# A change to a kernel

A Trainium2 kernel in Tile for eight cores. Each change is traced through the code before it is run; then its result is given, and at the end why.

## The inputs

From the reference program:

~~~python
D_MODEL = 1024
BATCH = 1
SEQ = 1024
DEPTH = 1
SSD_EXPAND = 2
D_INNER = SSD_EXPAND * D_MODEL
SSD_HEAD_DIM = 64
SSD_HEADS = D_INNER // SSD_HEAD_DIM
SSD_GROUPS = 4
SSD_HEADS_PER_GROUP = SSD_HEADS // SSD_GROUPS
SSD_STATE = 128
SSD_CONV = 4
SSD_CHUNK = 128
SSD_CONV_DIM = D_INNER + 2 * SSD_GROUPS * SSD_STATE
MLA_HEADS = 16
MLA_Q_LORA = 256
MLA_KV_LORA = 128
MLA_NOPE = 64
MLA_ROPE = 32
MLA_QK_DIM = MLA_NOPE + MLA_ROPE
MLA_V_DIM = 64
MLA_WIDTH = MLA_HEADS * MLA_V_DIM
ROPE_THETA = 10000.0
ATTN_Q_BLOCK = 128
D_FF = 2816
FFN_CONV = 3
NORM_EPS = 1e-6
OFF_Z = D_INNER
OFF_XBC = OFF_Z + SSD_CONV_DIM
OFF_DT = OFF_XBC + SSD_HEADS
OFF_QA = OFF_DT + MLA_Q_LORA
OFF_KVA = OFF_QA + MLA_KV_LORA
OFF_KR = OFF_KVA + MLA_ROPE
IN_COLS = OFF_KR + 2 * D_MODEL
kernel_name = "hybrid_ssd_mla_gated_convffn"
~~~

The reference program's inputs, by name, type and shape, before any split over the cores:

~~~text
x: bfloat16 [1, 1024, 1024]
norm_mix_g: bfloat16 [1, 1024]
w_in: bfloat16 [1, 1024, 7616]
conv_ssd_w: bfloat16 [1, 4, 3072]
conv_ssd_b: bfloat16 [1, 3072]
dt_bias: bfloat16 [1, 32]
a_log: bfloat16 [1, 32]
d_skip: bfloat16 [1, 32]
ssd_norm_g: bfloat16 [1, 2048]
w_ssd_proj: bfloat16 [1, 2048, 1024]
q_a_norm_g: bfloat16 [1, 256]
w_uq: bfloat16 [1, 256, 1536]
kv_a_norm_g: bfloat16 [1, 128]
w_ukv: bfloat16 [1, 128, 2048]
q_norm_g: bfloat16 [1, 96]
k_norm_g: bfloat16 [1, 96]
w_mla_proj: bfloat16 [1, 1024, 1024]
gate_b: bfloat16 [1, 2048]
w_o: bfloat16 [1, 1024, 1024]
norm_ffn_g: bfloat16 [1, 1024]
w_up: bfloat16 [1, 1024, 5632]
conv_ffn_w: bfloat16 [1, 3, 5632]
conv_ffn_b: bfloat16 [1, 5632]
w_down: bfloat16 [1, 2816, 1024]
~~~

## The kernel

This version passes the check below.

~~~python
import ml_dtypes
import numpy as np
import concourse.bass as bass
from concourse import mybir
A = mybir.AluOpType
AF = mybir.ActivationFunctionType
BF = mybir.dt.bfloat16
F16 = mybir.dt.float16
F32 = mybir.dt.float32
AX = mybir.AxisListType
G8 = [list(range(8))]
NEG = -1.0e30
EPS = 1e-6
SCALE = 96.0 ** -0.5
def input_shard_spec():
    return {"x": (None, ("core_a", "core_b", "hbm"), None)}
def _consts():
    i = np.arange(128)
    ident = np.eye(128, dtype=np.float32)
    triu = (i[:, None] <= i[None, :]).astype(np.float32)
    slow = (i[:, None] > i[None, :]).astype(np.float32)
    mneg = np.where(i[None, :] > i[:, None], NEG, 0.0).astype(np.float32)
    mnegT = np.ascontiguousarray(mneg.T)
    ones = np.ones((128, 128), np.float32)
    return np.concatenate([ident, triu, slow, mneg, mnegT, ones, 2.0 * ident], 1).astype(ml_dtypes.bfloat16)
def _rope():
    inv = (1.0 / (np.float32(10000.0) ** (np.arange(0, 32, 2, dtype=np.float32) / np.float32(32)))).astype(np.float32)
    ang = (np.arange(1024, dtype=np.float32)[:, None] * inv[None, :]).astype(np.float32)
    cs = np.stack([np.cos(ang), np.sin(ang)], 1).astype(np.float32)
    return np.ascontiguousarray(cs.reshape(8, 128, 32).transpose(1, 0, 2).reshape(128, 256))
def _halo():
    m = np.ones((8, 128, 2), np.float32)
    m[0] = 0.0
    return m.reshape(8 * 128, 2)
def kernel(tc, ins, outs):
    nc = tc.nc
    V, S, T, GP = nc.vector, nc.scalar, nc.tensor, nc.gpsimd
    ds = bass.ds
    W = ins["w_in"][0]
    Wk = W.rearrange("(k p) n -> p k n", p=128)
    c_dram = nc.inline_tensor(_consts(), name="c_bf")
    r_dram = nc.inline_tensor(_rope(), name="c_rope")
    h_dram = nc.inline_tensor(_halo(), name="c_halo")
    with tc.sbuf_pool(name="top", bufs=1) as top:
        ps_ctx = tc.psum_pool(name="ps", bufs=1)
        ps = ps_ctx.__enter__()
        def pa(shape, dt=F32, nm="pa"):
            return ps.tile(shape, dt, name=nm, tag="a", bufs=4)
        def pw(shape, dt=F32, nm="pw"):
            return ps.tile(shape, dt, name=nm, tag="w", bufs=2)
        ring_ctx = tc.tile_pool(name="ring", bufs=9)
        ring = ring_ctx.__enter__()
        def slot(shape=(128, 8, 512), dt=BF, nm="wr"):
            return ring.tile(list(shape), dt, name=nm, tag="wr")
        ms_ctx = tc.manual_schedule()
        ms_ctx.__enter__()
        xo = top.tile([128, 1024], BF, name="xo")
        xh = top.tile([2, 1024], BF, name="xh")
        nc.sync.dma_start(out=xo[:], in_=ins["x"][0])
        eps = top.tile([128, 1], F32, name="eps")
        V.memset(eps[:], EPS)
        dum0 = top.tile([128, 1], F32, name="dum0")
        S.activation(dum0[:], eps[:], AF.Square)
        cb = top.tile([128, 896], BF, name="cb")
        nc.sync.dma_start(out=cb[:], in_=c_dram[:, :])
        ident, triu, slow = cb[:, 0:128], cb[:, 128:256], cb[:, 256:384]
        mneg, mnegT, ones, ident2 = cb[:, 384:512], cb[:, 512:640], cb[:, 640:768], cb[:, 768:896]
        pid = nc.sync.partition_id()
        grp = pid // 2
        ve = top.tile([11, 128], BF, name="ve")
        row = lambda n, r: ins[n].rearrange("o (r c) -> (o r) c", c=128)
        nc.scalar.dma_start(out=ve[0:8, :], in_=row("norm_mix_g", 8))
        nc.scalar.dma_start(out=ve[8:10, :], in_=row("q_a_norm_g", 2))
        w448 = slot(nm="w448")
        nc.sync.dma_start(out=w448[:, :, 0:448], in_=Wk[:, :, 5120:5568])
        wx = slot(nm="wx")
        nc.sync.dma_start(out=wx[:, :, 0:256], in_=Wk[:, :, ds(2048 + pid * 256, 256)])
        bcv = top.tile([128, 64 + 192 + 4], BF, name="bcv")
        xs = top.tile([128, 16], BF, name="xs")
        nc.sync.dma_start(out=xs[:], in_=ins["x"][0][126:128, :].flatten().rearrange("(p f) -> p f", p=128))
        cwt = top.tile([5, 512], BF, name="cwt")
        cw, cbias = ins["conv_ssd_w"][0], ins["conv_ssd_b"]
        for (o, n, c0) in ((0, 256, pid * 256), (256, 128, 2048 + grp * 128), (384, 128, 2560 + grp * 128)):
            nc.sync.dma_start(out=cwt[0:4, o : o + n], in_=cw[:, ds(c0, n)])
            nc.sync.dma_start(out=cwt[4:5, o : o + n], in_=cbias[:, ds(c0, n)])
        hTo = top.tile([128, 8, 130], F16, name="hTo")
        vecE = top.tile([128, 11], F32, name="vecE")
        vecC = top.tile([128, 4, 6], F32, name="vecC")
        vecL = top.tile([128, 40], F32, name="vecL")
        gbh = top.tile([128, 16], F32, name="gbh")
        vecF = top.tile([128, 4, 44], F32, name="vecF")
        ts_ = top.tile([128, 8, 130], BF, name="ts_")
        tm_ = top.tile([128, 8, 130], BF, name="tm_")
        yT = top.tile([128, 8, 2, 130], BF, name="yT")
        oT = top.tile([128, 8, 130], BF, name="oT")
        id16 = top.tile([128, 128], F16, name="id16")
        GP.tensor_copy(id16[:], ident)
        p1_ctx = tc.tile_pool(name="p1", bufs=1)
        p1 = p1_ctx.__enter__()
        pA_ctx = tc.tile_pool(name="pA", bufs=1, side="right")
        pA = pA_ctx.__enter__()
        def rsq(out, ms, shape, nm, ms2=None):
            h = p1.tile(shape, F32, name=nm + "m", tag=nm + "m")
            yi = p1.tile(shape, mybir.dt.int32, name=nm + "i", tag=nm + "i")
            t = p1.tile(shape, F32, name=nm + "t", tag=nm + "t")
            y2 = p1.tile(shape, F32, name=nm + "y", tag=nm + "y")
            if ms2 is not None:
                V.tensor_tensor(h[:], ms, ms2, A.add)
                ms = h[:]
            V.tensor_scalar(h[:], ms, 0.5, 0.5 * EPS, A.mult, A.add)
            V.tensor_scalar(yi[:], h[:].bitcast(mybir.dt.int32), -0.5, float(0x5F3759DF - 0x400000), A.mult, A.add)
            y = yi[:].bitcast(F32)
            for o in (y2[:], out):
                if shape[-1] == 1:
                    V.scalar_tensor_tensor(t[:], y, h[:], y, A.mult, A.mult)
                else:
                    V.tensor_tensor(t[:], y, y, A.mult)
                    V.tensor_tensor(t[:], t[:], h[:], A.mult)
                V.scalar_tensor_tensor(o, t[:], 1.5, y, A.subtract, A.mult)
                y = o
        junk = p1.tile([128, 1024], BF, name="junk", tag="cv", bufs=2)
        st = pA.tile([128, 8], F32, name="st")
        xn = p1.tile([128, 1024], F16, name="xn", tag="cv", bufs=2)
        S.activation(junk[:, 0:576], xo[:, 0:576], AF.Square, accum_out=st[:, 0:1], scale=1.0 / 32)
        V.tensor_tensor_reduce(junk[:, 576:1024], xo[:, 576:1024], xo[:, 576:1024], 1.0 / 1024, 0.0, A.mult, A.add, st[:, 6:7])
        nc.scalar.dma_start(out=ve[10:11, :], in_=row("kv_a_norm_g", 1))
        nc.scalar.dma_start(out=bcv[:, 0:32], in_=ins["dt_bias"][0:1, :].partition_broadcast(128))
        nc.scalar.dma_start(out=bcv[:, 32:64], in_=ins["a_log"][0:1, :].partition_broadcast(128))
        rsq(st[:, 1:2], st[:, 0:1], [128, 1], "n0", ms2=st[:, 6:7])
        V.tensor_scalar(xn[:, 0:512], xo[:, 0:512], st[:, 1:2], None, A.mult)
        V.tensor_scalar(xn[:, 512:1024], xo[:, 512:1024], st[:, 1:2], None, A.mult)
        pv = pa([128, 11], BF, "pv")
        T.transpose(pv[:], ve[:], ident[0:11, 0:11])
        V.tensor_copy(vecE[:], pv[:])
        hT = p1.tile([128, 2, 8, 4, 128], F16, name="hT", tag="big16")
        latA = slot((128, 8, 384), F16, nm="latA")
        krA = p1.tile([128, 8, 32], F32, name="krA")
        dtaA = p1.tile([128, 8, 8], F32, name="dtaA")
        xhA = p1.tile([128, 8, 16], BF, name="xhA")
        cc_ctx = tc.collective(replica_groups=G8, shared_outs=[hT[:], latA[:], krA[:], dtaA[:], yT[:], oT[:], xhA[:]], sems=8)
        cc = cc_ctx.__enter__()
        for q in range(2):
            pt = pa([128, 4, 128], F16, "ptx")
            for i in range(4):
                k = q * 4 + i
                T.transpose(pt[:, i, :], xn[:, k * 128 : (k + 1) * 128], id16[:])
            V.tensor_tensor(
                hTo[:, 4 * q : 4 * q + 4, 2:130], pt[:], vecE[:, 4 * q : 4 * q + 4].unsqueeze(2).to_broadcast([128, 4, 128]), A.mult
            )
            cc.remote_dma_broadcast_einops(
                hT[:, q], hTo[:, 4 * q : 4 * q + 4, 2:130], remote_sem=cc.sems[q], repeat="R p k t -> S p R k t"
            )
        cc.wait_inc(cc.sems[0], 16, acquire=[hT[:, 0]])
        cc.wait_inc(cc.sems[1], 16, acquire=[hT[:, 1]])
        pm = pa([128, 448], F32, "pm")
        for k in range(8):
            T.matmul(pm[:], hTo[:, k, 2:130], w448[:, k, 0:448], start=k == 0, stop=k == 7)
        dta = pA.tile([128, 8, 2, 4], F32, name="dta")
        dtr = pA.tile([128, 32], F32, name="dtr")
        dta_a = pA.tile([128, 32], F32, name="dta_a")
        an = pA.tile([128, 32], F32, name="an")
        lat = pA.tile([128, 3, 128], F16, name="lat")
        krs = p1.tile([128, 32], F32, name="krs")
        lt = pA.tile([128, 384], F16, name="lt")
        S.activation(junk[:, 0:256], pm[:, 32:288], AF.Square, accum_out=st[:, 2:3], scale=1.0 / 16)
        S.activation(junk[:, 0:128], pm[:, 288:416], AF.Square, accum_out=st[:, 3:4], scale=128.0 ** -0.5)
        rsq(st[:, 4:6], st[:, 2:4], [128, 2], "n1")
        V.tensor_scalar(lt[:, 0:256], pm[:, 32:288], st[:, 4:5], None, A.mult)
        V.tensor_scalar(lt[:, 256:384], pm[:, 288:416], st[:, 5:6], None, A.mult)
        S.activation(krs[:], pm[:, 416:448], AF.Copy)
        V.tensor_tensor(dtr[:], pm[:, 0:32], bcv[:, 0:32], A.add)
        xc = p1.tile([128, 4, 1024], BF, name="xc")
        PX = {}
        def inproj_mm(m, kh):
            for hf in range(2):
                if kh == 0:
                    PX[m, hf] = pa([128, 512], F32, "px")
                px = PX[m, hf]
                for k in range(4 * kh, 4 * kh + 4):
                    T.matmul(px[:], wx[:, k, m * 128 : (m + 1) * 128], hT[:, k // 4, 4 * hf : 4 * hf + 4, k % 4, :], start=k == 0, stop=k == 7)
        def inproj_ev(m):
            pre = pA.tile([128, 1027], BF, name="pre", tag="pre", bufs=4)
            V.memset(pre[:, 0:3], 0.0)
            for hf in range(2):
                S.activation(pre[:, 3 + 512 * hf : 515 + 512 * hf], PX[m, hf][:], AF.Copy)
            return pre
        def tap3(m, pre):
            cv = p1.tile([128, 1024], F32, name="cv", tag="cv", bufs=2)
            S.activation(cv[:], pre[:, 3:1027], AF.Identity, bias=vecC[:, m, 4:5], scale=vecC[:, m, 3:4])
            return cv
        def tap(m, k, pre, cv):
            V.scalar_tensor_tensor(cv[:], pre[:, k : k + 1024], vecC[:, m, k : k + 1], cv[:], A.mult, A.add)
        def conv(m, pre, cv):
            for k in range(3):
                tap(m, k, pre, cv)
        def csilu(m, cv):
            S.activation(xc[:, m, :], cv[:], AF.Silu)
        pvc = pa([128, 4, 6], BF, "pvc")
        for m in range(4):
            T.transpose(pvc[:, m, 0:5], cwt[:, m * 128 : (m + 1) * 128], ident[0:5, 0:5])
        V.tensor_copy(vecC[:, :, 0:5], pvc[:, :, 0:5])
        dtap = pA.tile([128, 2, 4, 128], BF, name="dtap")
        def pconv(m, pre):
            px = pw([128, 1024], F32, "pcv")
            for hf in range(2):
                for k in range(4):
                    T.matmul(px[:, 512 * hf : 512 * hf + 512], dtap[:, m - 2, k, :], pre[:, 512 * hf + k : 512 * hf + k + 512], start=k == 0, stop=k == 3)
            return px
        def psilu(m, px):
            S.activation(xc[:, m, :], px[:], AF.Silu, bias=vecC[:, m, 4:5])
        inproj_mm(0, 0)
        pl = pa([128, 3, 128], F16, "pl")
        for i in range(3):
            T.transpose(pl[:, i, :], lt[:, i * 128 : (i + 1) * 128], id16[:])
        V.tensor_tensor(lat[:], pl[:], vecE[:, 8:11].unsqueeze(2).to_broadcast([128, 3, 128]), A.mult)
        cc.remote_dma_broadcast_einops(latA[:], lat[:].rearrange("p a b -> p (a b)"), remote_sem=cc.sems[2], repeat="R p f -> S p R f")
        cc.remote_dma_broadcast_einops(krA[:], krs[:], remote_sem=cc.sems[3], repeat="R p f -> S p R f")
        inproj_mm(1, 0)
        S.activation(an[:], bcv[:, 32:64], AF.Exp)
        S.activation(dta_a[:], dtr[:], AF.Abs)
        S.activation(dta_a[:], dta_a[:], AF.Exp, scale=-1.0)
        S.activation(dta_a[:], dta_a[:], AF.Ln, bias=1.0)
        V.scalar_tensor_tensor(
            dta[:, :, 0, :], dtr[:].rearrange("p (s h) -> p s h", s=8), 0.0, dta_a[:].rearrange("p (s h) -> p s h", s=8), A.max, A.add
        )
        V.scalar_tensor_tensor(
            dta[:, :, 1, :], dta[:, :, 0, :], -1.0, an[:].rearrange("p (s h) -> p s h", s=8), A.mult, A.mult
        )
        cc.remote_dma_broadcast_einops(
            dtaA[:], dta[:].rearrange("p s a b -> p s (a b)"), remote_sem=cc.sems[4], rearrange="R p S f -> S p R f"
        )
        cc.remote_dma_broadcast_einops(xhA[:], xs[:], remote_sem=cc.sems[7], repeat="R p f -> S p R f")
        cc.wait_inc(cc.sems[2], 16, acquire=[latA[:]])
        cc.wait_inc(cc.sems[3], 16, acquire=[krA[:]])
        cc.wait_inc(cc.sems[4], 16, acquire=[dtaA[:]])
        cc.wait_inc(cc.sems[7], 16, acquire=[xhA[:]])
        for e in range(2):
            GP.tensor_tensor(
                dtap[:, e], ident.unsqueeze(1).to_broadcast([128, 4, 128]), vecC[:, 2 + e, 0:4].unsqueeze(2).to_broadcast([128, 4, 128]), A.mult
            )
        inproj_mm(0, 1)
        p0 = inproj_ev(0)
        inproj_mm(1, 1)
        q1_ = inproj_ev(1)
        order = p1.tile([1, 8], F32, name="order")
        nc.sync.dma_start(out=order[:, 0:4].bitcast(F16), in_=hT[0:1, 0, 7, 0, 0:8])
        wuq = pA.tile([128, 2, 192], BF, name="wuq")
        wukv = pA.tile([128, 256], BF, name="wukv")
        nc.sync.dma_start(out=wuq[:], in_=ins["w_uq"][0].rearrange("(k p) n -> p k n", p=128)[:, :, ds(pid * 192, 192)])
        nc.sync.dma_start(out=wukv[:], in_=ins["w_ukv"][0][:, ds(pid * 256, 256)])
        nc.sync.dma_start(out=bcv[:, 64:160], in_=ins["q_norm_g"][0:1, :].partition_broadcast(128))
        nc.sync.dma_start(out=bcv[:, 160:256], in_=ins["k_norm_g"][0:1, :].partition_broadcast(128))
        rp = top.tile([128, 8, 2, 16], F32, name="rp")
        nc.sync.dma_start(out=rp[:].rearrange("p a b c -> p (a b c)"), in_=r_dram[:, :])
        order2 = p1.tile([1, 8], F32, name="order2")
        nc.sync.dma_start(out=order2[:], in_=dtaA[0:1, 7, :])
        nc.sync.dma_start(out=wx[:, :, 256:384], in_=Wk[:, :, ds(4096 + grp * 128, 128)])
        nc.sync.dma_start(out=wx[:, :, 384:512], in_=Wk[:, :, ds(4608 + grp * 128, 128)])
        for r in range(2):
            nc.sync.dma_start(out=xh[r : r + 1, :].rearrange("r (q f) -> r q f", f=16), in_=xhA[64 * r : 64 * r + 64, ds((pid + 7) % 8, 1), :])
        wz = slot((128, 8, 256), nm="wz")
        nc.sync.dma_start(out=wz[:], in_=Wk[:, :, ds(pid * 256, 256)])
        nc.sync.dma_start(out=bcv[:, 256:260], in_=ins["d_skip"][0:1, ds(pid * 4, 4)].partition_broadcast(128))
        vl1 = top.tile([40, 128], BF, name="vl1")
        nc.sync.dma_start(out=vl1[0:16, :], in_=row("ssd_norm_g", 16))
        nc.sync.dma_start(out=vl1[16:24, :], in_=row("norm_ffn_g", 8))
        nc.sync.dma_start(out=vl1[24:40, :], in_=row("gate_b", 16))
        hm = top.tile([128, 2], F32, name="hm")
        nc.sync.dma_start(out=hm[:], in_=h_dram[ds(pid * 128, 128), :])
        vl2 = top.tile([88, 128], BF, name="vl2")
        vl3 = top.tile([88, 128], BF, name="vl3")
        cfw = ins["conv_ffn_w"][0].rearrange("k (t c) -> (k t) c", c=128)
        nc.sync.dma_start(out=vl2[:], in_=cfw[0:88, :])
        nc.sync.dma_start(out=vl3[0:44, :], in_=cfw[88:132, :])
        nc.sync.dma_start(out=vl3[44:88, :], in_=row("conv_ffn_b", 44))
        def wchunk(src):
            t = slot()
            for s in range(2):
                nc.sync.dma_start(out=t[:, s * 4 : s * 4 + 4, :], in_=src[:, s * 4 : s * 4 + 4, :])
            return t
        qa = slot((128, 8, 2, 96), F32, nm="qa")
        ka = slot((128, 8, 2, 96), F32, nm="ka")
        wg = [wchunk(Wk[:, :, 5568 + 512 * i : 5568 + 512 * (i + 1)]) for i in range(4)]
        v1 = p1.tile([128, 8, 2, 66], BF, name="v1")
        qb = pA.tile([128, 8, 2, 96], F16, name="qb")
        kb_ = pA.tile([128, 8, 2, 98], F16, name="kb_")
        GP.memset(v1[:], 1.0)
        GP.memset(kb_[:, :, :, 96:98], 32.0)
        tabs = pA.tile([128, 2, 4, 8, 16], F32, name="tabs")
        gqk = pA.tile([128, 64], F32, name="gqk")
        for e in range(1, -1, -1):
            for i, (cs, g) in enumerate(((0, 0), (1, 1), (1, 0), (0, 1))):
                o = 64 + 96 * e + 64 + 16 * g
                GP.tensor_tensor(tabs[:, e, i], rp[:, :, cs, :], bcv[:, o : o + 16].unsqueeze(1).to_broadcast([128, 8, 16]), A.mult)
        GP.tensor_tensor(gqk[:], bcv[:, 64:128], bcv[:, 160:224], A.mult)
        def qkv(R):
            pq = pa([128, 448], F32, "pq")
            for k in range(2):
                T.matmul(pq[:, 0:192], latA[:, R, k * 128 : (k + 1) * 128], wuq[:, k, :], start=k == 0, stop=k == 1)
            T.matmul(pq[:, 192:448], latA[:, R, 256:384], wukv[:], start=True, stop=True)
            kv = pq[:, 192:448].rearrange("p (h d) -> p h d", h=2)
            S.activation(qa[:, R, :, :], pq[:, 0:192].rearrange("p (h d) -> p h d", h=2), AF.Copy)
            S.activation(v1[:, R, :, 0:64], kv[:, :, 64:128], AF.Copy)
            V.tensor_copy(ka[:, R, :, 0:64], kv[:, :, 0:64])
        for h in range(2):
            GP.tensor_copy(ka[:, :, h, 64:96], krA[:])
        kro = pA.tile([128, 8, 32], F32, name="kro")
        qro = pA.tile([128, 8, 2, 32], F32, name="qro")
        ta = pA.tile([128, 8, 2, 16], F32, name="ta")
        tb = pA.tile([128, 8, 2, 16], F32, name="tb")
        ssq = p1.tile([128, 2, 16], F32, name="ssq")
        rr = p1.tile([128, 2, 16], F32, name="rr")
        def krope():
            for (o, i1, i2, op) in ((0, 0, 1, A.subtract), (16, 2, 3, A.add)):
                GP.tensor_tensor(ta[:, :, 0], krA[:, :, 0:16], tabs[:, 1, i1], A.mult)
                GP.tensor_tensor(tb[:, :, 0], krA[:, :, 16:32], tabs[:, 1, i2], A.mult)
                GP.tensor_tensor(kro[:, :, o : o + 16], ta[:, :, 0], tb[:, :, 0], op)
        def qrope():
            bq = lambda i: tabs[:, 0, i].unsqueeze(2).to_broadcast([128, 8, 2, 16])
            for (o, i1, i2, op) in ((0, 0, 1, A.subtract), (16, 2, 3, A.add)):
                GP.tensor_tensor(ta[:], qa[:, :, :, 64:80], bq(i1), A.mult)
                GP.tensor_tensor(tb[:], qa[:, :, :, 80:96], bq(i2), A.mult)
                GP.tensor_tensor(qro[:, :, :, o : o + 16], ta[:], tb[:], op)
        def stats(e, src):
            for hf in range(2):
                sq = pA.tile([128, 8, 96], F32, name="sq", tag="sq", bufs=2)
                S.activation(sq[:], src[:, 4 * hf : 4 * hf + 4].rearrange("p r h d -> p (r h) d"), AF.Square, scale=96.0 ** -0.5)
                V.reduce_sum(ssq[:, e, 8 * hf : 8 * hf + 8], sq[:], axis=AX.X)
        krope()
        for R in range(8):
            qkv(R)
        qrope()
        stats(0, qa)
        stats(1, ka)
        v0 = tap3(0, p0)
        conv(0, p0, v0)
        kas = ka[:].rearrange("p r h d -> p (r h) d")
        GP.tensor_tensor(kas[:, :, 0:64], kas[:, :, 0:64], gqk[:].unsqueeze(1).to_broadcast([128, 16, 64]), A.mult)
        w1_ = tap3(1, q1_)
        ms_ctx.__exit__(None, None, None)
        ms_ctx = tc.manual_schedule(engines={mybir.EngineType.Pool, mybir.EngineType.SP, mybir.EngineType.PE})
        ms_ctx.__enter__()
        inproj_mm(2, 0)
        inproj_mm(2, 1)
        p2_ = inproj_ev(2)
        csilu(0, v0)
        inproj_mm(3, 0)
        inproj_mm(3, 1)
        rsq(rr[:], ssq[:], [128, 2, 16], "n3")
        V.tensor_scalar(rr[:, 1], rr[:, 1], SCALE, None, A.mult)
        r3 = lambda e: rr[:, e, :].unsqueeze(2)
        GP.tensor_tensor(
            qb[:].rearrange("p r h d -> p (r h) d")[:, :, 64:96], qro[:].rearrange("p r h d -> p (r h) d"), r3(0).to_broadcast([128, 16, 32]), A.mult
        )
        GP.tensor_tensor(
            kb_[:, :, :, 64:96],
            kro[:].unsqueeze(2).to_broadcast([128, 8, 2, 32]),
            rr[:, 1, :].rearrange("p (r h) -> p r h", h=2).unsqueeze(3).to_broadcast([128, 8, 2, 32]),
            A.mult,
        )
        V.tensor_tensor(
            qb[:].rearrange("p r h d -> p (r h) d")[:, :, 0:64], qa[:].rearrange("p r h d -> p (r h) d")[:, :, 0:64], r3(0).to_broadcast([128, 16, 64]), A.mult
        )
        V.tensor_tensor(kb_[:].rearrange("p r h d -> p (r h) d")[:, :, 0:64], kas[:, :, 0:64], r3(1).to_broadcast([128, 16, 64]), A.mult)
        px2 = pconv(2, p2_)
        p3_ = inproj_ev(3)
        px3 = pconv(3, p3_)
        psilu(2, px2)
        psilu(3, px3)
        qT = [p1.tile([97, 1024], F16, name="qT%d" % h) for h in range(2)]
        kT = [p1.tile([97, 1024], F16, name="kT%d" % h) for h in range(2)]
        def tpose(src, dst, h, nd, hf, eng):
            p = pa([97, 4, 128], F16, "ptq")
            for i in range(4):
                T.transpose(p[0:nd, i, :], src[:, 4 * hf + i, h, 0:nd], id16[:])
            o = dst[h][0:nd, 512 * hf : 512 * hf + 512]
            i_ = p[0:nd].rearrange("p a b -> p (a b)")
            if eng == 0:
                V.tensor_copy(o, i_)
            else:
                S.activation(o, i_, AF.Copy)
        zs = p1.tile([128, 8, 256], BF, name="zs")
        def zstep(R):
            pz = pa([128, 2, 256], F32, "pz")
            for r in range(2):
                for k in range(8):
                    T.matmul(pz[:, r, :], hT[:, k // 4, R + r, k % 4, :], wz[:, k, :], start=k == 0, stop=k == 7)
            zt = p1.tile([128, 2, 256], BF, name="zt", tag="zt", bufs=2)
            S.activation(zt[:], pz[:], AF.Tanh, scale=0.5)
            V.scalar_tensor_tensor(zs[:, R : R + 2, :], zt[:], 1.0, pz[:], A.add, A.mult)
        sth = p1.tile([2, 4], F32, name="sth")
        xhn = pA.tile([2, 1024], F16, name="xhn", tag="pre", bufs=4)
        S.activation(xhn[:], xh[:], AF.Square, accum_out=sth[:, 0:1], scale=1.0 / 32)
        rsq(sth[:, 1:2], sth[:, 0:1], [2, 1], "n2")
        V.tensor_scalar(xhn[:], xh[:], sth[:, 1:2], None, A.mult)
        conv(1, q1_, w1_)
        zstep(0)
        for h in range(2):
            tpose(qb, qT, h, 96, 0, 1)
            tpose(kb_, kT, h, 97, 0, 0)
        csilu(1, w1_)
        for h in range(2):
            tpose(qb, qT, h, 96, 1, 1)
            tpose(kb_, kT, h, 97, 1, 0)
        pth = pa([128, 8, 2], F16, "pth")
        for k in range(8):
            T.transpose(pth[:, k, :], xhn[:, k * 128 : (k + 1) * 128], id16[0:2, 0:2])
        V.tensor_tensor(hTo[:, :, 0:2], pth[:], vecE[:, 0:8].unsqueeze(2).to_broadcast([128, 8, 2]), A.mult)
        ms_ctx.__exit__(None, None, None)
        ms_ctx = tc.manual_schedule(engines={mybir.EngineType.SP, mybir.EngineType.Pool})
        ms_ctx.__enter__()
        pA_ctx.__exit__(None, None, None)
        ringB_ctx = tc.tile_pool(name="ringB", bufs=4, side="right", reuse_waits="tile")
        ringB = ringB_ctx.__enter__()
        wur = ins["w_up"][0].rearrange("(k p) n -> p k n", p=128)
        wdr = ins["w_down"][0].rearrange("(k p) n -> p k n", p=128)
        wq = []
        def upload(ch, pool):
            wu = pool.tile([128, 8, 512], BF, name="wr", tag="wr")
            nc.sync.dma_start(out=wu[:, :, 0:256], in_=wur[:, :, ch * 256 : ch * 256 + 256])
            nc.sync.dma_start(out=wu[:, :, 256:512], in_=wur[:, :, 2816 + ch * 256 : 2816 + ch * 256 + 256])
            wq.append(wu)
        mx = p1.tile([128, 2, 8], F32, name="mx")
        mq = p1.tile([128, 2, 8], F16, name="mq")
        def A1(h, j):
            nk = (j + 1) * 128
            s1 = pw([128, 1024], F32, "s1")
            for c0 in range(0, nk, 512):
                c1 = min(nk, c0 + 512)
                last = c1 == nk
                T.matmul(s1[:, c0:c1], qT[h][0:96, j * 128 : (j + 1) * 128], kT[h][0:96, c0:c1], start=True, stop=not last)
                if last:
                    T.matmul(s1[:, nk - 128 : nk], ident, mneg, start=False, stop=True)
            V.reduce_max(mx[:, h, j : j + 1], s1[:, 0:nk], axis=AX.X)
        def A2(h, hf):
            hs = slice(4 * hf, 4 * hf + 4)
            V.tensor_scalar(mq[:, h, hs], mx[:, h, hs], -1.0 / 32, None, A.mult)
            p = pa([1, 4, 128], F16, "pmq")
            for i in range(4):
                T.transpose(p[:, i, :], mq[:, h, 4 * hf + i : 4 * hf + i + 1], id16[:])
            S.activation(qT[h][96:97, 512 * hf : 512 * hf + 512], p[:].rearrange("p a b -> p (a b)"), AF.Copy)
        PT = {}
        def A3(h, hf, kb2):
            if kb2 == 0:
                if hf == 0:
                    PT[h, 0] = p1.tile([128, 4, 512], BF, name="PT0", tag="cv", bufs=2)
                elif h == 0:
                    pt1 = p1.tile([128, 2, 8, 512], BF, name="PT1", tag="big16")
                    PT[0, 1], PT[1, 1] = pt1[:, 0], pt1[:, 1]
            P = PT[h, hf]
            s2 = pw([128, 2, 512], F32, "s2")
            for e in range(2):
                kb = 2 * kb2 + e
                o = max(0, (kb - 4 * hf) * 128)
                dg = kb >= 4 * hf
                T.matmul(s2[:, e, o:512], kT[h][0:97, kb * 128 : (kb + 1) * 128], qT[h][0:97, 512 * hf + o : 512 * hf + 512], start=True, stop=not dg)
                if dg:
                    T.matmul(s2[:, e, o : o + 128], ident, mnegT, start=False, stop=True)
                    S.activation(P[:, kb, o:512], s2[:, e, o:512], AF.Exp)
            if 2 * kb2 < 4 * hf:
                S.activation(P[:, 2 * kb2 : 2 * kb2 + 2, :], s2[:], AF.Exp)
        ob = p1.tile([128, 8, 130], BF, name="ob")
        def A4(j):
            hf, jj = j // 4, j % 4
            po = pa([128, 2, 66], F32, "po")
            for h in range(2):
                for kb in range(j + 1):
                    T.matmul(po[:, h, 0:65], PT[h, hf][:, kb, jj * 128 : jj * 128 + 128], v1[:, kb, h, 0:65], start=kb == 0, stop=kb == j)
            rc = p1.tile([128, 2, 1], F32, name="rc", tag="rc", bufs=2)
            V.reciprocal(rc[:], po[:, :, 64:65])
            ot = p1.tile([128, 2, 64], BF, name="ot", tag="ot", bufs=2)
            V.tensor_tensor(ot[:], po[:, :, 0:64], rc[:].to_broadcast([128, 2, 64]), A.mult)
            return ot
        def A5(j, ot):
            pto = pa([128, 128], BF, "pto")
            T.transpose(pto[:], ot[:].rearrange("p a b -> p (a b)"), ident)
            S.activation(ob[:, j, 2:130], pto[:], AF.Copy)
            S.activation(ob[:, (j + 1) % 8, 0:2], pto[:, 126:128], AF.Copy)
        def gate(m):
            pg = pa([128, 130], F32, "pg")
            for k in range(8):
                T.matmul(pg[:], wg[m // 4][:, k, (m % 4) * 128 : (m % 4) * 128 + 128], hTo[:, k, :], start=k == 0, stop=k == 7)
            dst = ts_[:, m, :] if m < 8 else tm_[:, m - 8, :]
            S.activation(dst, pg[:], AF.Tanh, bias=gbh[:, m : m + 1], scale=0.5)
        ab = p1.tile([128, 8, 4], BF, name="ab")
        ec = p1.tile([128, 3, 8, 4], F32, name="ec")
        yb = p1.tile([128, 8, 2, 130], BF, name="yb")
        sf = p1.tile([128, 256], F32, name="sf")
        dD = p1.tile([128, 4, 128], BF, name="dD")
        dsk = p1.tile([128, 4], F32, name="dsk")
        def h4(ap):
            return ap.rearrange("p (h d) -> p h d", h=4)
        def bd(ap):
            return ap.unsqueeze(2).to_broadcast([128, 4, 64])
        D = {}
        def B0():
            GP.tensor_copy(ab[:], dtaA[:, :, 4:8])
            pc = pa([128, 3, 32], F32, "pc")
            abf = ab[:].rearrange("p a b -> p (a b)")
            T.matmul(pc[:, 0, :], triu, abf, start=True, stop=True)
            T.matmul(pc[:, 1, :], slow, abf, start=True, stop=True)
            T.matmul(pc[:, 2, :], ones, abf, start=True, stop=True)
            S.activation(ec[:].rearrange("p a b c -> p a (b c)"), pc[:], AF.Exp)
        def B1a(c):
            wt = p1.tile([128, 4, 128], BF, name="wt", tag="wt", bufs=2)
            GP.tensor_tensor(
                wt[:], triu.unsqueeze(1).to_broadcast([128, 4, 128]), dtaA[:, c, 4:8].unsqueeze(2).to_broadcast([128, 4, 128]), A.mult
            )
            D["wt", c] = wt
        def B1b(c):
            cs = slice(c * 128, (c + 1) * 128)
            pt = pa([128, 3, 128], BF, "pxt")
            for i in range(3):
                T.transpose(pt[:, i, :], xc[:, i, cs], ident)
            xbt = p1.tile([128, 3, 128], BF, name="xbt", tag="xbt", bufs=2)
            S.activation(xbt[:], pt[:], AF.Copy)
            xt = xbt[:, 0:2, :].rearrange("p a b -> p (a b)")
            xdt = p1.tile([128, 256], BF, name="xdt", tag="xdt", bufs=2)
            V.tensor_tensor(h4(xdt[:]), h4(xt), bd(dtaA[:, c, 0:4]), A.mult)
            D["x", c] = (xbt, xt, xdt)
            if c < 7:
                xde = p1.tile([128, 256], BF, name="xde", tag="xde", bufs=2)
                GP.tensor_tensor(h4(xde[:]), h4(xdt[:]), bd(ec[:, 1, c, :]), A.mult)
                D["xde", c] = xde
        def B2(c):
            cs = slice(c * 128, (c + 1) * 128)
            pseg = pa([128, 512], F32, "pseg")
            T.matmul(pseg[:], slow, D["wt", c][:].rearrange("p a b -> p (a b)"), start=True, stop=True)
            et = p1.tile([128, 4, 128], BF, name="et", tag="et", bufs=2)
            S.activation(et[:].rearrange("p a b -> p (a b)"), pseg[:], AF.Exp)
            psc = pa([128, 128], F32, "psc")
            T.matmul(psc[:], xc[:, 2, cs], xc[:, 3, cs], start=True, stop=True)
            sc = p1.tile([128, 128], BF, name="sc", tag="sc", bufs=2)
            V.tensor_tensor(sc[:], psc[:], triu, A.mult)
            mt = p1.tile([128, 4, 128], BF, name="mt", tag="mt", bufs=2)
            V.tensor_tensor(mt[:], et[:], sc[:].unsqueeze(1).to_broadcast([128, 4, 128]), A.mult)
            D["mt", c] = mt
        def B2s(c):
            if c == 7:
                return
            pst = pa([128, 256], F32, "pst")
            T.matmul(pst[:], D["x", c][0][:, 2, :], D["xde", c][:], start=True, stop=True)
            sbp = p1.tile([128, 256], BF, name="sbp", tag="sbp", bufs=2)
            if c == 0:
                V.tensor_copy(sf[:], pst[:])
            else:
                V.tensor_tensor(sf[:], sf[:], pst[:], A.add)
            GP.tensor_copy(sbp[:], sf[:])
            if c < 6:
                GP.tensor_tensor(h4(sf[:]), h4(sf[:]), bd(ec[:, 2, c + 1, :]), A.mult)
            D["s", c + 1] = sbp
        def B3(c):
            cs = slice(c * 128, (c + 1) * 128)
            _, xt, xdt = D["x", c]
            mt = D["mt", c]
            py = pa([128, 2, 256], F32, "py")
            if c > 0:
                T.matmul(py[:, 1, :], xc[:, 3, cs], D["s", c][:], start=True, stop=True)
            for h in range(4):
                hs = slice(h * 64, (h + 1) * 64)
                T.matmul(py[:, 0, hs], dD[:, h, :], xt[:, hs], start=True, stop=False)
                T.matmul(py[:, 0, hs], mt[:, h, :], xdt[:, hs], start=False, stop=True)
            yt = p1.tile([128, 256], F32, name="yt", tag="yt", bufs=2)
            if c > 0:
                V.tensor_tensor(h4(yt[:]), h4(py[:, 1, :]), bd(ec[:, 0, c, :]), A.mult)
                V.tensor_tensor(yt[:], yt[:], py[:, 0, :], A.add)
                yin = yt[:]
            else:
                yin = py[:, 0, :]
            yg = p1.tile([128, 256], BF, name="yg", tag="yg", bufs=2)
            V.scalar_tensor_tensor(yg[:], yin, 0.5, zs[:, c, :], A.mult, A.mult)
            D["yg", c] = yg
        def B4(c):
            pty = pa([128, 2, 128], BF, "pty")
            for t in range(2):
                T.transpose(pty[:, t, :], D["yg", c][:, t * 128 : (t + 1) * 128], ident)
            S.activation(yb[:, c, :, 2:130], pty[:], AF.Copy)
            S.activation(yb[:, (c + 1) % 8, :, 0:2], pty[:, :, 126:128], AF.Copy)
        pv1 = pa([128, 40], BF, "pv1")
        T.transpose(pv1[:], vl1[:], ident[0:40, 0:40])
        V.tensor_copy(vecL[:], pv1[:])
        GP.tensor_scalar(gbh[:], vecL[:, 24:40], 0.5, None, A.mult)
        pv2 = pa([128, 2, 88], BF, "pv2")
        T.transpose(pv2[:, 0, :], vl2[:], ident[0:88, 0:88])
        T.transpose(pv2[:, 1, :], vl3[:], ident[0:88, 0:88])
        V.tensor_copy(vecF[:].rearrange("p a b -> p (a b)"), pv2[:].rearrange("p a b -> p (a b)"))
        GP.tensor_copy(dsk[:], bcv[:, 256:260])
        GP.tensor_tensor(dD[:], ident.unsqueeze(1).to_broadcast([128, 4, 128]), dsk[:].unsqueeze(2).to_broadcast([128, 4, 128]), A.mult)
        wmr = ins["w_mla_proj"][0].rearrange("(k p) n -> p k n", p=128)
        wm = [wchunk(wmr[:, :, nn * 512 : nn * 512 + 512]) for nn in range(2)]
        for ch in range(4):
            upload(ch, ringB)
        wsr = ins["w_ssd_proj"][0].rearrange("(k p) n -> p k n", p=128)
        ws = [wchunk(wsr[:, kk * 8 : kk * 8 + 8, nn * 512 : nn * 512 + 512]) for kk in range(2) for nn in range(2)]
        wor = ins["w_o"][0].rearrange("(k p) n -> p k n", p=128)
        wo = [wchunk(wor[:, :, nn * 512 : nn * 512 + 512]) for nn in range(2)]
        att = []
        add = lambda f, *a: att.append((f, a))
        for i in range(4):
            add(A1, 0, i)
        add(A2, 0, 0)
        for i in range(4):
            add(A1, 1, i)
        add(A2, 1, 0)
        for i in range(4, 8):
            add(A1, 0, i)
        add(A3, 0, 0, 0)
        add(A1, 1, 4)
        add(A3, 0, 0, 1)
        add(A1, 1, 5)
        add(A2, 0, 1)
        add(A1, 1, 6)
        add(A3, 1, 0, 0)
        add(A1, 1, 7)
        add(A3, 1, 0, 1)
        add(A2, 1, 1)
        OT = {}
        def A4s(j):
            OT[j] = A4(j)
        def A5s(j):
            A5(j, OT[j])
        for i in range(4):
            add(A3, 0, 1, i)
            add(A4s, i)
            if i > 0:
                add(A5s, i - 1)
        for i in range(4):
            add(A3, 1, 1, i)
            if i == 0:
                add(A5s, 3)
        for i in range(4, 8):
            add(A4s, i)
            if i > 4:
                add(A5s, i - 1)
        add(A5s, 7)
        ssd = []
        adds = lambda f, *a: ssd.append((f, a))
        adds(B0)
        adds(B1a, 0)
        adds(B1b, 0)
        adds(B1a, 1)
        adds(B2, 0)
        for c in range(8):
            adds(B2s, c)
            if c < 7:
                adds(B1b, c + 1)
            if c < 6:
                adds(B1a, c + 2)
            adds(B3, c)
            if c < 7:
                adds(B2, c + 1)
            if c > 0:
                adds(B4, c - 1)
        adds(B4, 7)
        fill = [(gate, (m,)) for m in range(4)]
        late = [(gate, (m,)) for m in range(4, 7)]
        allw = []
        zl = [(zstep, (r,)) for r in range(2, 8, 2)]
        for lst, span, off in ((att, 0.95, 0.0), (ssd, 0.96, 0.03), (zl, 0.5, 0.02), (fill, 0.9, 0.1), (late, 0.1, 1.0)):
            n = len(lst)
            for i, s in enumerate(lst):
                allw.append((off + span * i / n, s))
        allw.sort(key=lambda t: t[0])
        if True:
            for _, (f, a) in allw:
                f(*a)
                if f is A5s and a[0] == 7:
                    cc.remote_dma_broadcast_einops(oT[:], ob[:], remote_sem=cc.sems[5], rearrange="R p S f -> S p R f")
            cc.remote_dma_broadcast_einops(
                yT[:].rearrange("p a b c -> p a (b c)"), yb[:].rearrange("p a b c -> p a (b c)"), remote_sem=cc.sems[6], rearrange="R p S f -> S p R f"
            )
            ms_ctx.__exit__(None, None, None)
            ms_ctx = tc.manual_schedule()
            ms_ctx.__enter__()
            for m in range(7, 12):
                gate(m)
            cc.wait_inc(cc.sems[5], 16, acquire=[oT[:]])
            cc.wait_inc(cc.sems[6], 16, acquire=[yT[:]])
        cc_ctx.__exit__(None, None, None)
        p1_ctx.__exit__(None, None, None)
        with tc.tile_pool(name="p2", bufs=1, reuse_waits="tile") as p2, tc.tile_pool(name="ring2", bufs=3, reuse_waits="tile") as ring2:
            def download(kk, nn, pool):
                n = min(8, 22 - kk * 8)
                t = pool.tile([128, 8, 512], BF, name="wr", tag="wr")
                nc.sync.dma_start(out=t[:, 0:n, :], in_=wdr[:, kk * 8 : kk * 8 + n, nn * 512 : nn * 512 + 512])
                return t
            ysq = p2.tile([128, 16, 130], BF, name="ysq", tag="ysq")
            m2a = p2.tile([128, 8, 130], F32, name="m2a")
            rs = p2.tile([128, 4, 130], BF, name="rs")
            lnt = p2.tile([128, 4, 130], F32, name="lnt")
            yn = p2.tile([128, 16, 130], BF, name="yn")
            mix = p2.tile([128, 8, 130], BF, name="mix")
            x1 = p2.tile([128, 8, 130], BF, name="x1")
            x1q = p2.tile([128, 8, 130], BF, name="x1q")
            h2 = p2.tile([128, 8, 130], BF, name="h2")
            r2 = p2.tile([128, 130], BF, name="r2")
            r2l = p2.tile([128, 130], F32, name="r2l")
            act = p2.tile([128, 22, 128], BF, name="act")
            yo = p2.tile([128, 1024], BF, name="yo")
            yall = p2.tile([128, 8, 1024], BF, name="yall")
            for ch in range(4, 7):
                upload(ch, ring2)
            yTf = yT[:].rearrange("p a b c -> p (a b) c")
            pss = pw([128, 2, 512], F32, "pss")
            for g in range(4):
                sl = slice(4 * g, 4 * g + 4)
                if g % 2 == 0:
                    S.activation(ysq[:, sl, :], yTf[:, sl, :], AF.Square)
                else:
                    V.tensor_tensor(ysq[:, sl, :], yTf[:, sl, :], yTf[:, sl, :], A.mult)
            for m in range(12, 16):
                gate(m)
            dum = p2.tile([128, 1], F32, name="dum")
            S.activation(dum[:], eps[:], AF.Ln)
            for g in range(4):
                for i in range(4):
                    T.matmul(pss[:, g // 2, (g % 2) * 130 : (g % 2) * 130 + 130], ones, ysq[:, 4 * g + i, :], start=i == 0, stop=i == 3)
            S.activation(lnt[:].rearrange("p (a b) c -> p a (b c)", a=2), pss[:, :, 0:260], AF.Ln, bias=eps[:], scale=1.0 / 512)
            S.activation(rs[:], lnt[:], AF.Exp, scale=-0.5)
            for k in range(16):
                V.tensor_scalar(yn[:, k, :], yTf[:, k, :], vecL[:, k : k + 1], None, A.mult)
            for m in range(8):
                pys = pa([128, 130], F32, "pym")
                for k in range(8):
                    T.matmul(pys[:], wm[m // 4][:, k, (m % 4) * 128 : (m % 4) * 128 + 128], oT[:, k, :], start=k == 0, stop=k == 7)
                if m < 4:
                    V.scalar_tensor_tensor(m2a[:, m, :], tm_[:, m, :], 1.0, pys[:], A.add, A.mult)
                else:
                    g = m - 4
                    V.tensor_tensor(
                        yn[:, 4 * g : 4 * g + 4, :], yn[:, 4 * g : 4 * g + 4, :], rs[:, g, :].unsqueeze(1).to_broadcast([128, 4, 130]), A.mult
                    )
                    V.scalar_tensor_tensor(m2a[:, m, :], tm_[:, m, :], 1.0, pys[:], A.add, A.mult)
            for m in range(8):
                nn, mc = m // 4, slice((m % 4) * 128, (m % 4) * 128 + 128)
                pys = pa([128, 130], F32, "pys")
                for k in range(16):
                    T.matmul(pys[:], ws[(k // 8) * 2 + nn][:, k % 8, mc], yn[:, k, :], start=k == 0, stop=k == 15)
                m1 = p2.tile([128, 130], F32, name="m1", tag="m1", bufs=2)
                V.scalar_tensor_tensor(m1[:], ts_[:, m, :], 1.0, pys[:], A.add, A.mult)
                GP.tensor_tensor(mix[:, m, :], m1[:], m2a[:, m, :], A.add)
            S.activation(dum[:], eps[:], AF.Sqrt)
            hu = p2.tile([128, 8, 130], BF, name="hu", tag="ysq")
            pss2 = pa([128, 130], F32, "pss2")
            for m in range(8):
                nn, mc = m // 4, slice((m % 4) * 128, (m % 4) * 128 + 128)
                px = pw([128, 130], F32, "pxo")
                T.matmul(px[:], wo[nn][:, 0, mc], mix[:, 0, :], start=True, stop=False)
                T.matmul(px[:, 2:130], xo[:, m * 128 : (m + 1) * 128], ident2, start=False, stop=False)
                T.matmul(px[:, 0:2], xh[:, m * 128 : (m + 1) * 128], ident2[0:2, 0:2], start=False, stop=False)
                for k in range(1, 8):
                    T.matmul(px[:], wo[nn][:, k, mc], mix[:, k, :], start=False, stop=k == 7)
                S.activation(x1q[:, m, :], px[:], AF.Square, scale=0.5)
                V.tensor_scalar(x1[:, m, :], px[:], 0.5, None, A.mult)
                V.tensor_scalar(hu[:, m, :], x1[:, m, :], vecL[:, 16 + m : 17 + m], None, A.mult)
                if m > 0:
                    T.matmul(pss2[:], ones, x1q[:, m - 1, :], start=m == 1, stop=False)
            T.matmul(pss2[:], ones, x1q[:, 7, :], start=False, stop=True)
            NU = 3
            def up_mm(i, src):
                wu, e = wq[i // 2], i % 2
                pu = ps2.tile([128, 2, 130], F32, name="pu", tag="u", bufs=8)
                for gv in range(2):
                    for k in range(8):
                        T.matmul(pu[:, gv, :], wu[:, k, gv * 256 + e * 128 : gv * 256 + e * 128 + 128], src[:, k, :], start=k == 0, stop=k == 7)
                return pu
            CV = {}
            def up_ev(i, u):
                cvs = []
                for gv in range(2):
                    mi = i + 22 * gv
                    cvt = p2.tile([128, 128], F32, name="cvt%d" % gv, tag="cvt%d" % gv, bufs=4)
                    S.activation(cvt[:], u[:, gv, 2:130], AF.Identity, bias=vecF[:, 3, mi : mi + 1], scale=vecF[:, 2, mi : mi + 1])
                    cvs.append(cvt)
                for tap in (1, 0):
                    for gv in range(2):
                        mi, cvt = i + 22 * gv, cvs[gv]
                        V.scalar_tensor_tensor(cvt[:], u[:, gv, tap : tap + 128], vecF[:, tap, mi : mi + 1], cvt[:], A.mult, A.add)
                CV[i] = cvs
                if i > 0:
                    up_fin(i - 1)
            def up_fin(i):
                sg = p2.tile([128, 128], F32, name="sg", tag="sg", bufs=3)
                S.activation(sg[:], CV[i][0][:], AF.Silu)
                if i == 21:
                    V.tensor_tensor(act[:, i, :], sg[:], CV[i][1][:], A.mult)
                else:
                    GP.tensor_tensor(act[:, i, :], sg[:], CV[i][1][:], A.mult)
            S.activation(r2l[:], pss2[:], AF.Sqrt, bias=eps[:], scale=1.0 / 1024)
            V.reciprocal(r2l[:], r2l[:])
            V.tensor_copy(r2[:], r2l[:])
            S.activation(dum[:], eps[:], AF.Silu)
            ps_ctx.__exit__(None, None, None)
            ps2_ctx = tc.psum_pool(name="ps2", bufs=1, reuse_waits="tile")
            ps2 = ps2_ctx.__enter__()
            PU = [up_mm(i, hu) for i in range(NU)]
            V.tensor_tensor(r2[:, 0:2], r2[:, 0:2], hm[:], A.mult)
            for q in range(2):
                V.tensor_tensor(
                    h2[:, 4 * q : 4 * q + 4, :], hu[:, 4 * q : 4 * q + 4, :], r2[:].unsqueeze(1).to_broadcast([128, 4, 130]), A.mult
                )
            ms_ctx.__exit__(None, None, None)
            for ch in range(7, 9):
                upload(ch, ring)
            wd = [download(0, 0, ring)]
            for ch in range(9, 11):
                upload(ch, ring)
            wd += [download(kk, nn, ring) for nn in range(2) for kk in range(3) if kk + nn]
            ms_ctx = tc.manual_schedule()
            ms_ctx.__enter__()
            for i in range(NU):
                u = p2.tile([128, 2, 130], F32, name="ur", tag="ur", bufs=2)
                V.tensor_tensor(u[:], PU[i][:], r2[:].unsqueeze(1).to_broadcast([128, 2, 130]), A.mult)
                up_ev(i, u)
            def down_mm(pd, o, n, k0, k1, c0=0):
                w3 = wd[3 * (o // 512) : 3 * (o // 512) + 3]
                oo = o % 512
                for k in range(k0, k1):
                    T.matmul(pd[:, c0 : c0 + n], act[:, k, :], w3[k // 8][:, k % 8, oo : oo + n], start=k == 0, stop=k == 21)
                    if k == 0:
                        for m in range(n // 128):
                            T.matmul(pd[:, c0 + m * 128 : c0 + (m + 1) * 128], x1[:, o // 128 + m, 2:130], ident, start=False, stop=False)
            for i in range(NU, 22):
                up_ev(i, up_mm(i, h2))
            up_fin(21)
            with tc.collective(replica_groups=G8, shared_outs=[yall[:]], sems=4) as cc:
                pi = 0
                for di, (po, pn, cuts) in enumerate(((0, 512, (256, 256)), (512, 384, (384,)), (896, 128, (128,)))):
                    pd = ps2.tile([128, pn], F32, name="pd%d" % di, tag="u", bufs=8)
                    down_mm(pd, po, pn, 0, 22)
                    o = po
                    for n in cuts:
                        S.activation(yo[:, o : o + n], pd[:, o - po : o - po + n], AF.Copy)
                        cc.remote_dma_broadcast_einops(
                            yall[:, :, o : o + n], yo[:, o : o + n], remote_sem=cc.sems[pi], repeat="R p f -> S p R f"
                        )
                        cc.wait_inc(cc.sems[pi], 16, acquire=[yall[:, :, o : o + n]])
                        nc.sync.dma_start(
                            out=outs[0][0].rearrange("(r p) f -> p r f", p=128)[:, :, o : o + n], in_=yall[:, :, o : o + n]
                        )
                        o += n
                        pi += 1
            ms_ctx.__exit__(None, None, None)
            ps2_ctx.__exit__(None, None, None)
        ringB_ctx.__exit__(None, None, None)
        ring_ctx.__exit__(None, None, None)
~~~

## The check

Each version is built for the chip and then run in the instruction-level simulator with its race detector on. The run must end, and the outputs must be finite and agree with the reference within bounds. A version can fail by a data race, a semaphore race, a deadlock, NaN or inf, wrong values, a read of memory that it has not written, or a refusal by the build. The simulator fills memory that was never written with NaN and refuses most reads of bytes that still belong to an earlier tile. Tile gives a tile its slot at its first write; tiles of one tag take their slots in the order in which the code first writes them, while other ready work may be reordered; a deadlock over slots is found when the kernel is built. The race detector takes semaphore waits and drains, with what follows from them, as order. Queue order serves between TensorE's matmuls and transposes, except in the row-tile case below; on another engine it does not order a compute instruction's write after an earlier compute instruction's read, whatever the distance. It also counts as data races, when nothing orders them, two engines on one PSUM bank and 32-partition quadrant, reads included; two matmuls from different row tiles of one tiling mode into one bank and quadrant; and two Pool instructions in which different Q7 cores both read or both write the same 16 partitions, the cores being counted from each operand's start partition. A wait on an engine's compute instruction covers its earlier compute instructions. Most reads of SBUF or PSUM bytes last written under another tensor's name are refused, padding included.

## Change 1, to the kernel above

~~~diff
--- before.py
+++ after.py
@@ -71,18 +71,19 @@
         row = lambda n, r: ins[n].rearrange("o (r c) -> (o r) c", c=128)
         nc.scalar.dma_start(out=ve[0:8, :], in_=row("norm_mix_g", 8))
         nc.scalar.dma_start(out=ve[8:10, :], in_=row("q_a_norm_g", 2))
+        nc.scalar.dma_start(out=ve[10:11, :], in_=row("kv_a_norm_g", 1))
         w448 = slot(nm="w448")
         nc.sync.dma_start(out=w448[:, :, 0:448], in_=Wk[:, :, 5120:5568])
         wx = slot(nm="wx")
         nc.sync.dma_start(out=wx[:, :, 0:256], in_=Wk[:, :, ds(2048 + pid * 256, 256)])
         bcv = top.tile([128, 64 + 192 + 4], BF, name="bcv")
-        xs = top.tile([128, 16], BF, name="xs")
-        nc.sync.dma_start(out=xs[:], in_=ins["x"][0][126:128, :].flatten().rearrange("(p f) -> p f", p=128))
         cwt = top.tile([5, 512], BF, name="cwt")
         cw, cbias = ins["conv_ssd_w"][0], ins["conv_ssd_b"]
         for (o, n, c0) in ((0, 256, pid * 256), (256, 128, 2048 + grp * 128), (384, 128, 2560 + grp * 128)):
             nc.sync.dma_start(out=cwt[0:4, o : o + n], in_=cw[:, ds(c0, n)])
             nc.sync.dma_start(out=cwt[4:5, o : o + n], in_=cbias[:, ds(c0, n)])
+        xs = top.tile([128, 16], BF, name="xs")
+        nc.sync.dma_start(out=xs[:], in_=ins["x"][0][126:128, :].flatten().rearrange("(p f) -> p f", p=128))
         hTo = top.tile([128, 8, 130], F16, name="hTo")
         vecE = top.tile([128, 11], F32, name="vecE")
         vecC = top.tile([128, 4, 6], F32, name="vecC")
@@ -123,7 +124,6 @@
         xn = p1.tile([128, 1024], F16, name="xn", tag="cv", bufs=2)
         S.activation(junk[:, 0:576], xo[:, 0:576], AF.Square, accum_out=st[:, 0:1], scale=1.0 / 32)
         V.tensor_tensor_reduce(junk[:, 576:1024], xo[:, 576:1024], xo[:, 576:1024], 1.0 / 1024, 0.0, A.mult, A.add, st[:, 6:7])
-        nc.scalar.dma_start(out=ve[10:11, :], in_=row("kv_a_norm_g", 1))
         nc.scalar.dma_start(out=bcv[:, 0:32], in_=ins["dt_bias"][0:1, :].partition_broadcast(128))
         nc.scalar.dma_start(out=bcv[:, 32:64], in_=ins["a_log"][0:1, :].partition_broadcast(128))
         rsq(st[:, 1:2], st[:, 0:1], [128, 1], "n0", ms2=st[:, 6:7])
@@ -195,10 +195,6 @@
                 tap(m, k, pre, cv)
         def csilu(m, cv):
             S.activation(xc[:, m, :], cv[:], AF.Silu)
-        pvc = pa([128, 4, 6], BF, "pvc")
-        for m in range(4):
-            T.transpose(pvc[:, m, 0:5], cwt[:, m * 128 : (m + 1) * 128], ident[0:5, 0:5])
-        V.tensor_copy(vecC[:, :, 0:5], pvc[:, :, 0:5])
         dtap = pA.tile([128, 2, 4, 128], BF, name="dtap")
         def pconv(m, pre):
             px = pw([128, 1024], F32, "pcv")
@@ -234,11 +230,15 @@
         cc.wait_inc(cc.sems[3], 16, acquire=[krA[:]])
         cc.wait_inc(cc.sems[4], 16, acquire=[dtaA[:]])
         cc.wait_inc(cc.sems[7], 16, acquire=[xhA[:]])
+        inproj_mm(0, 1)
+        pvc = pa([128, 4, 6], BF, "pvc")
+        for m in range(4):
+            T.transpose(pvc[:, m, 0:5], cwt[:, m * 128 : (m + 1) * 128], ident[0:5, 0:5])
+        V.tensor_copy(vecC[:, :, 0:5], pvc[:, :, 0:5])
         for e in range(2):
             GP.tensor_tensor(
                 dtap[:, e], ident.unsqueeze(1).to_broadcast([128, 4, 128]), vecC[:, 2 + e, 0:4].unsqueeze(2).to_broadcast([128, 4, 128]), A.mult
             )
-        inproj_mm(0, 1)
         p0 = inproj_ev(0)
         inproj_mm(1, 1)
         q1_ = inproj_ev(1)
@@ -711,6 +711,9 @@
             for m in range(12, 16):
                 gate(m)
             dum = p2.tile([128, 1], F32, name="dum")
+            hones = p2.tile([128, 130], F32, name="hones")
+            GP.memset(hones[:, 2:130], 1.0)
+            GP.tensor_copy(hones[:, 0:2], hm[:])
             S.activation(dum[:], eps[:], AF.Ln)
             for g in range(4):
                 for i in range(4):
@@ -787,14 +790,12 @@
                 else:
                     GP.tensor_tensor(act[:, i, :], sg[:], CV[i][1][:], A.mult)
             S.activation(r2l[:], pss2[:], AF.Sqrt, bias=eps[:], scale=1.0 / 1024)
-            V.reciprocal(r2l[:], r2l[:])
-            V.tensor_copy(r2[:], r2l[:])
+            GP.tensor_tensor(r2[:], hones[:], r2l[:], A.divide)
             S.activation(dum[:], eps[:], AF.Silu)
             ps_ctx.__exit__(None, None, None)
             ps2_ctx = tc.psum_pool(name="ps2", bufs=1, reuse_waits="tile")
             ps2 = ps2_ctx.__enter__()
             PU = [up_mm(i, hu) for i in range(NU)]
-            V.tensor_tensor(r2[:, 0:2], r2[:, 0:2], hm[:], A.mult)
             for q in range(2):
                 V.tensor_tensor(
                     h2[:, 4 * q : 4 * q + 4, :], hu[:, 4 * q : 4 * q + 4, :], r2[:].unsqueeze(1).to_broadcast([128, 4, 130]), A.mult
~~~

### Trace

1. Hunks, in order.
 - The `ve[10:11, :]` load moves up on the ScalarE queue, and the `xs` load moves below the `cwt` loads on SP.
 - The old `ve[10:11]` line goes.
 - The `pvc` block (a `pa` tile of PSUM tag "a", four transposes, a VectorE copy into `vecC`) leaves its place before `inproj_mm(0, 0)`.
 - It returns after `inproj_mm(0, 1)` and before `inproj_ev(0)`; the `dtap` Pool ops now follow `inproj_mm(0, 1)`.
 - New `hones` [128,130] F32 in `p2`, filled by Pool.
 - `r2` comes from one Pool divide; the reciprocal, the copy and the later `hm` multiply go.

2. `ve` and `xs`. `T.transpose(pv[:], ve[:], ...)` needs rows 0-7, 8-9 and 10; all three loads still precede it, into disjoint rows. `xs` is read first by the `cc.sems[7]` broadcast, far below its load. Both close by these lines.

3. `vecC` readers. `dtap` reads `vecC[:, 2 + e, 0:4]`, after the copy in the new text. `tap3` reads it after `qkv`. `psilu` is later still. No reader precedes the write.

4. PSUM tag "a", `bufs=4`. By hand:
 - `inproj_mm(0, 0)` first writes PX[0,0] and PX[0,1]: 2 live.
 - `pl` makes 3; its last access is the `lat` multiply, so it frees.
 - `inproj_mm(1, 0)` first writes PX[1,0] and PX[1,1]: 4 live once `pl` has freed.
 - `inproj_mm(0, 1)` continues PX[0,*] and takes no new slot.
 - `pvc` is a fifth tile.

 The old position took `pvc` before any PX, and its VectorE copy freed it. Which release can serve `pvc` now? PX[1,*] still needs `inproj_mm(1, 1)`, behind `pvc` on TensorE. PX[0,*] needs the ScalarE copies in `inproj_ev(0)`, written after `pvc`.

5. Can those ScalarE copies run while TensorE is held at `pvc`? Their PSUM input is complete after `inproj_mm(0, 1)`. They are on another engine, so text order alone does not block them. Their output is `pre`, whose first written line is `V.memset(pre[:, 0:3], 0.0)`. That memset gives `pre` its slot.

 This region is under `tc.manual_schedule()` with no engine list, so VectorE keeps text order: `V.tensor_copy(vecC[:, :, 0:5], pvc[:, :, 0:5])`, then the memset. The chain is:
 - `pvc` transposes wait for a slot from PX[0,*];
 - PX[0,*] waits for `S.activation(pre[:, 3 + 512 * hf ...], PX[m, hf][:])`;
 - that waits for `pre` to have its slot, given at the memset;
 - the memset is behind the `vecC` copy on VectorE;
 - the copy waits for the `pvc` transposes.

 The cycle closes.

6. Possible escape: the memset covers columns 0-2 and the activation columns 3 and up, so there is no byte overlap between them. If ScalarE's write could itself be the first write of `pre`, the cycle would open. Tiles of a tag are first written in the order of the code, and the code's first write to `pre` is the memset. With everything in manual order there is no other ready VectorE work to pull ahead. The printed lines do not show ScalarE being allowed to take the slot, so this remains the residual doubt.

7. `hones`. `GP.memset(hones[:, 2:130], 1.0)` and `GP.tensor_copy(hones[:, 0:2], hm[:])` cover all 130 columns before the divide, in disjoint columns. `hm` was loaded by DMA long before. Growth is 520 bytes per partition, small.

8. The divide. `r2l` is SBUF, written by the ScalarE Sqrt; `hones` and `r2` are SBUF, so Pool touches no PSUM. Values: 1/sqrt in columns 2-129; `hm`/sqrt in 0-1, which is 0 on core 0. `eps` keeps the divisor positive. It matches the old reciprocal followed by the halo multiply, apart from a bf16 rounding. The Trainium skill does not say whether Pool has a divide; it describes its TENSOR_TENSOR only by the add. `up_mm(i, hu)` does not read `r2`, and the `h2` and `ur` multiplies come after the divide in text, so Tile orders them across engines. No value fault.

9. Weighing. The only certain-looking fault is the fifth tag-"a" tile, placed ahead of the evacuation that must free a slot, with the evacuation's `pre` memset queued behind that tile's own copy. It would be met when the kernel is built, before the Pool divide matters. The forecast is a slot deadlock, with doubt left by step 6.

Verdict before the run: it deadlocks (chance of passing: 20 in 100).

### Result

The version was refused by the build.

~~~text
AssertionError: tensor_tensor on nc.gpsimd: divide with in0 dt.float32, in1 dt.float32 and out dt.bfloat16 has no Pool-engine datapath: with a floating-point out the Pool engine runs only pow, or add, subtract and mult on floating-point inputs (neuron-cc: NCC_IBIR766 "the Pool engine only supports pow/add/subtract/mult for float TensorTensor", or NCC_IXCG966 / NCC_IXCG083 when in0 is a 32- or 64-bit integer); use nc.vector.tensor_tensor
~~~

## Trying a fix

The message refuses a `tensor_tensor` on `nc.gpsimd`: a divide with in0 and in1 float32 and out bfloat16. The line is the change's `GP.tensor_tensor(r2[:], hones[:], r2l[:], A.divide)`, where `hones` and `r2l` are F32 and `r2` is BF. With a floating-point output the Pool engine has only pow, add, subtract and mult there. Step 8 asked whether Pool has a divide and left it open; this answers it. The other printed Pool `tensor_tensor` calls use mult, add or subtract, so none repeats the slip. One repair would form `hones` / `r2l` on an engine with that datapath. The message names `nc.vector.tensor_tensor`, and one VectorE divide keeps the merged halo mask and the single instruction in place of reciprocal, copy and multiply, which the change set out to have.

~~~diff
--- before.py
+++ after.py
@@ -791,5 +791,5 @@
                     GP.tensor_tensor(act[:, i, :], sg[:], CV[i][1][:], A.mult)
             S.activation(r2l[:], pss2[:], AF.Sqrt, bias=eps[:], scale=1.0 / 1024)
-            GP.tensor_tensor(r2[:], hones[:], r2l[:], A.divide)
+            V.tensor_tensor(r2[:], hones[:], r2l[:], A.divide)
             S.activation(dum[:], eps[:], AF.Silu)
             ps_ctx.__exit__(None, None, None)
~~~

VectorE takes the same SBUF operands, all starting at partition 0, and Tile orders it after the Pool fill and the ScalarE Sqrt. With tiles padded to 32 bytes, `hones` takes 544 bytes, which a hand count just fits. The main risk is hidden: the refusal comes as the instruction is created, before slots are assigned, so the `pvc` cycle of steps 4 and 5 is untested. If ScalarE may write `pre` first, it opens. The two outcomes weigh about evenly. Chance of passing: 46 in 100.

The patched version stopped with an error in the simulator.

~~~text
concourse.bass_interp.WorkerFailure: Worker process crashed during simulation: 1 (exit code 1), 2 (exit code 1), 3 (exit code 1), 4 (exit code 1), 5 (exit code 1), 6 (exit code 1), 7 (exit code 1), 8 (exit code 1)
Worker 1 raised NotImplementedError: DVE TensorTensor wait:S[Activation_88]>=156 out=[dt.bfloat16@r2_1610_set:[[130, 128], [1, 130]]] in=[dt.float32@hones_1670_set:[[130, 128], [1, 130]], dt.float32@r2l_1611_set:[[130, 128], [1, 130]]] op=AluOpType.divide  update:S[DVE_88]++1 layer=timed_kernel: divide has no VectorE implementation on trn2 (neuron-cc rejects it); use GpSimd
(The other workers' errors are in this exception's `raised`, and on stderr.)
~~~

### A second try, on top of the first

The first patch fell short: its reading of the Pool refusal held, but its replacement was no datapath either. The build now passes, so the `pvc` slot cycle feared in steps 4 and 5 did not close. The run reached the patched line, and Worker 1 refused a DVE TensorTensor from `hones` and `r2l` into `r2`: divide has no VectorE implementation on trn2. The advice to use GpSimd meets the earlier build refusal for a floating-point output, so no two-tensor divide serves on either engine. A repair has to form the quotient from supported operations. `V.reciprocal` on `r2l`, as in the passing kernel, followed by one multiply with `hones`, gives the masked bf16 `r2`. It keeps the change's `hones` and still removes the late `hm` multiply; only the reciprocal returns.

~~~diff
--- before.py
+++ after.py
@@ -791,5 +791,6 @@
                     GP.tensor_tensor(act[:, i, :], sg[:], CV[i][1][:], A.mult)
             S.activation(r2l[:], pss2[:], AF.Sqrt, bias=eps[:], scale=1.0 / 1024)
-            V.tensor_tensor(r2[:], hones[:], r2l[:], A.divide)
+            V.reciprocal(r2l[:], r2l[:])
+            V.tensor_tensor(r2[:], hones[:], r2l[:], A.mult)
             S.activation(dum[:], eps[:], AF.Silu)
             ps_ctx.__exit__(None, None, None)
~~~

The in-place reciprocal ran in the passing kernel, and VectorE tensor multiplies are used throughout. `hones` holds 1.0 in columns 2 to 129 and `hm` in 0 to 1, so `r2` keeps the old values up to bf16 rounding. Tile orders both lines after the Sqrt and the Pool fill, and before the `h2` and `ur` readers. Slots and space passed the build. What remains is a race unseen before the stop, which weighs little. Chance of passing: 90 in 100.

The patched version passed the check.

The pass confirms that the reciprocal and multiply are supported and that the moved `pvc` block builds; the patched version was not run on a chip. It cures the fault. It gives up the single divide and its place on Pool. A full-width VectorE multiply by `hones` stands where `V.tensor_copy(r2[:], r2l[:])` stood. Pool, which takes mult, is another place for that multiply.

## Why change 1 failed

The rule comes from the build's message: a Pool `tensor_tensor` with a floating-point output may only be pow, or add, subtract or mult on floating-point inputs. Shapes, memory and values play no part. The simulator adds a second rule: on trn2 VectorE has no tensor-by-tensor divide either. Before the change `V.reciprocal(r2l[:], r2l[:])`, `V.tensor_copy(r2[:], r2l[:])` and the later multiply by `hm` formed the value with no divide operator.

On a chip. The build refuses this version, so no program exists and nothing reaches a chip.

The trace in hindsight. Step 8 named the right instruction and left it open, then closed on "No value fault". Legality of divide was neither settled nor carried into step 9 as a rival forecast, though divide was the sole new operator among the Pool `tensor_tensor` calls.

Step 4 counted correctly that `pvc` is a fifth tag-"a" tile beside four still in use, but the cycle that step 5 closes does not stand. The patched version leaves the moved `pvc` block and the `pre` memset untouched and passed. Step 6 named a possible escape, ScalarE's write to `pre` not being held behind the memset, but treated it as residual doubt; which mechanism freed the slot is not shown by the printed lines. Step 5's "That memset gives `pre` its slot" was unsupported, since the rule that step 6 cites orders the tiles of one tag, not the writes within one tile. Step 9's "certain-looking" was therefore too strong, and its "before the Pool divide matters" was false: the divide is what stopped the build.

Step 3's order and step 7's coverage of `hones` hold.

To carry over. When a change moves arithmetic to the Pool engine, check the operator together with the dtypes: with a floating-point output `tensor_tensor` there takes pow, or add, subtract and mult on floating-point inputs, and divide is refused at build. Check the replacement engine's operator too: on trn2 VectorE has no such divide. An operator no other Pool line uses deserves a place in the forecast.
